# A change to a kernel

A Trainium2 kernel in Tile. Each change is traced through the code before it is run; then its result is given, and at the end why.

## The inputs

From the reference program:

~~~python
D_MODEL = 1024
BATCH = 1
SEQ = 512
DEPTH = 2
CHUNK = 64
N_A_LAYERS = DEPTH // 2
N_B_LAYERS = DEPTH - N_A_LAYERS
GMLP_BLOCK = 128
GMLP_WIDTH = D_MODEL
GMLP_GROUPS = 8
GMLP_GROUP_DIM = GMLP_WIDTH // GMLP_GROUPS
N_HEADS = 16
HEAD_DIM = D_MODEL // N_HEADS
LEFT_CHUNKS = 8
BAND = (LEFT_CHUNKS + 1) * CHUNK
PAD = LEFT_CHUNKS * CHUNK
REL_CLIP = 128
REL_SIZE = 2 * REL_CLIP + 1
D_FF = ((8 * D_MODEL // 3 + 127) // 128) * 128
CONV_WIDTH = 3
EPS = 1e-6
NEG_INF = -1e30
DEPTH_2 = 1
HEAD_DIM_2 = 64
FOX_HEADS = D_MODEL // 2 // HEAD_DIM_2
RWKV_HEADS = D_MODEL // 2 // HEAD_DIM_2
FOX_WIDTH = FOX_HEADS * HEAD_DIM_2
RWKV_WIDTH = RWKV_HEADS * HEAD_DIM_2
D_MIX = FOX_WIDTH + RWKV_WIDTH
Q_BLOCK = 128
RMS_EPS = 1e-6
LNX_EPS = 64e-5
DECAY_LORA = max(32, int(round(1.8 * D_MODEL ** 0.5 / 32)) * 32)
ICLR_LORA = max(32, int(round(1.8 * D_MODEL ** 0.5 / 32)) * 32)
GATE_LORA = max(32, int(round(0.6 * D_MODEL ** 0.8 / 32)) * 32)
FOX_COLS = sum(FOX_SPLITS)
def setup_inputs(seed=0):
    out = dict(first_inputs(seed))
    for name, value in second_inputs(seed + 1).items():
        if name != "x":
            out[name + "_2"] = value
    return out
def setup_inputs(seed=0):
    import zlib
    import numpy as np
    out = dict(_drawn_inputs(seed))
    spreads = {}
    factors = {'kv_norm_g': 3.061,
     'b_norm_g': 5.455,
     'norm1_g_2': 3.347,
     'fox_qn_g_2': 7.299,
     'fox_kn_g_2': 8.0,
     'fox_on_g_2': 18.885,
     'rw_decay_up_2': 8.0,
     'rw_a0_2': 3.077,
     'rw_iclr_up_2': 3.083,
     'rw_lnx_g_2': 21.804,
     'rw_lnx_b_2': 24.329,
     'final_g_2': 7.917,
     'norm2_g_2': 3.243}
    for name, (base, spread) in spreads.items():
        noise = np.random.default_rng([zlib.crc32(name.encode()), seed]).standard_normal(out[name].shape)
        drawn = base * np.exp(spread * noise) if base else spread * noise
        out[name] = __import__('jax').numpy.asarray(drawn.astype(out[name].dtype))
    for name, factor in factors.items():
        out[name] = (out[name] * factor).astype(out[name].dtype)
    return out
~~~

## The kernel

This version passes the check below. Parts that the changes do not touch are left out, as marked.

~~~python
from contextlib import ExitStack
import collections
import concourse.bass as bass
import concourse.tile as tile
from concourse import mybir
F32 = mybir.dt.float32
F32R = mybir.dt.float32r
BF16 = mybir.dt.bfloat16
I32 = mybir.dt.int32
AF = mybir.ActivationFunctionType
ALU = mybir.AluOpType
AX = mybir.AxisListType
# ... lines 13 to 17 left out
NT = S // 128
DFF = 2816
NEG = -1e30
class Builder:
# ... lines 22 to 26 left out
    def mark(self, name):
        pass
    def pool(self, **kw):
        if kw.get("space") is not DRAM:
            kw["reuse_waits"] = "tile"
        return self.tc.tile_pool(**kw)
# ... lines 33 to 38 left out
    def split(self, src, name="sp", pool=None):
# ... lines 40 to 42 left out
        nc.scalar.copy(hi, src)
        nc.vector.tensor_sub(lo, src, hi)
        return hi, lo
    def split_scaled(self, src, col, name="sg"):
        nc = self.nc
        hi, lo = self.op(name=name + "h"), self.op(name=name + "l")
        nc.scalar.activation(hi, src, AF.Copy, scale=col)
        nc.vector.scalar_tensor_tensor(lo, src, col, hi, op0=ALU.mult, op1=ALU.subtract)
# ... lines 51 to 77 left out
    def dense(self, w, krow0, xs, c0, cn, evac, gw=512, gain=None):
# ... lines 79 to 81 left out
        while g0 < cn:
            gn = min(gw, cn - g0)
            nm = -(-gn // 128)
            ps = [self.ps.tile([128, S], F32, name="mm", tag="mm") for _ in range(nm)]
            for (k0, kn) in self.ksplit(nk, gn):
                wt = self.weights(w, krow0 + k0, kn, c0 + g0, gn, gain)
                for m in range(nm):
                    mc = min(128, gn - m * 128)
                    for k in range(kn):
                        wh, wl = wt[k]
                        xh, xl = xs[k0 + k]
                        cols = slice(m * 128, m * 128 + mc)
# ... lines 94 to 100 left out
    def dense_tok(self, w, xs, c0, evac, gain=None, early=None):
        nc = self.nc
        nk = len(xs)
        ps = [self.ps.tile([128, 512], F32, name="mm", tag="mm") for _ in range(NT)]
        for (k0, kn) in self.ksplit(nk, 512):
            wt = early.pop(0) if early else self.weights(w, k0, kn, c0, 512, gain)
            for t in range(NT):
                tt = slice(t * 128, t * 128 + 128)
# ... lines 109 to 123 left out
    def sumsq(self, src, acc, first):
        nc = self.nc
        if first:
            nc.scalar.activation(acc, src, AF.Square)
        else:
            sq = self.t("sq")
            nc.scalar.activation(sq, src, AF.Square)
# ... lines 131 to 133 left out
        ps = self.ps.tile([128, S], F32, name="rs", tag="rs", bufs=1)
        nc.tensor.matmul(ps, self.ones, acc, start=True, stop=True)
# ... lines 136 to 167 left out
    def setup(self, keep):
        self.mark("setup")
# ... lines 170 to 179 left out
        ps = self.ps.tile([128, S], F32, name="rp", tag="mm")
# ... lines 181 to 213 left out
    def params(self):
# ... lines 215 to 218 left out
        for i in (0, 3):
            ps = self.ps.tile([128, S], F32, name="rp", tag="mm")
# ... lines 221 to 232 left out
    def load_x(self):
        self.mark("load_x")
# ... lines 235 to 257 left out
    def gmlp(self):
        self.mark("gmlp")
# ... lines 260 to 282 left out
        for h in range(2):
            ps = self.ps.tile([128, S], F32, name="wT", tag="mm")
# ... lines 285 to 291 left out
        nc.vector.reduce_sum(vr[:, 0], vss.rearrange("p (t h) -> p t h", h=2), axis=AX.X)
# ... lines 293 to 317 left out
    def zeros(self):
        nc = self.nc
        self.xdr = self.dram.tile([8 * NT, 128, 2, 128], F32, name="xdr")
# ... lines 321 to 323 left out
    def zero_part(self, i):
        nc = self.nc
        if i < NT:
            z = lambda n: self.zt[:, None, :].to_broadcast([128, n, 256])
            nc.sync.dma_start(self.xdr[8 * i:8 * i + 8].rearrange("i s o t -> s i (o t)"), z(8))
            nc.sync.dma_start(self.racc[1][i * 128:(i + 1) * 128].rearrange("s (a d) -> s a d", a=4), z(4))
    def ffn(self, l):
        self.mark(f"ffn{l}")
# ... lines 332 to 385 left out
    def rel_tile(self, m):
        nc, sk = self.nc, self.relsk
        pitch = 128 * 512 + 512
        T = self.relT[m % 2]
# ... lines 390 to 394 left out
    def attn_v(self):
        self.mark("attn_v")
# ... lines 397 to 406 left out
    def attn_qko(self):
        self.mark("attn_qk")
# ... lines 409 to 433 left out
        def halves(j):
            return [slice(64 * x, 64 * x + 64) for x in (j, 1 - j)]
# ... lines 436 to 474 left out
        def scores(m, i, js):
            W = (i + 1) * 128
# ... lines 477 to 479 left out
            pS = self.ps2.tile([128, S], F32, name="pS", tag="pS")[:, :n * W].rearrange("p (j w) -> p j w", j=n)
            for x, j in enumerate(js):
                for y in range(2):
                    nc.tensor.matmul(pS[:, x], Q[m][j][y][:, i * 128:(i + 1) * 128], K[m][j][:, :W], start=y == 0, stop=y == 1)
            st = self.misc.tile([128, 3, 2], F32, name="st", tag="st", bufs=8)
            P = self.t("P")[:, :n * W].rearrange("p (j w) -> p j w", j=n)
            for x, j in enumerate(js):
                nc.vector.tensor_tensor_reduce(pS[:, x], pS[:, x], T[m][j][:, S - W:], 1.0, 3e38, op0=ALU.add, op1=ALU.min,
# ... lines 488 to 495 left out
        def transposed(m, i, js, P, st):
            W = (i + 1) * 128
            pT = self.ps2.tile([128, S], F32, name="pT", tag="pT", bufs=1)
            for x in range(len(js)):
                for k in range(i + 1):
                    c = slice(x * W + k * 128, x * W + k * 128 + 128)
                    nc.tensor.transpose(pT[:, c], P[:, x, k * 128:(k + 1) * 128], self.ident)
            t = self.t("PT")
            nc.scalar.copy(t[:, :len(js) * W], pT[:, :len(js) * W])
            for x, j in enumerate(js):
                PT[m, i, j] = t[:, x * W:x * W + W]
# ... lines 507 to 521 left out
        def column(wt, m, evac):
            ps = self.ps.tile([128, S], F32, name="mm", tag="mm")
# ... lines 524 to 528 left out
        def projections():
            qk, w = {}, {}
            gw = 384
            def get(m):
                if m < KD:
                    c = slice(128 * m, 128 * m + 128)
# ... lines 535 to 541 left out
            for m in range(KD):
                yield from column(qk[m][0], m, ev_k)
                yield from column(qk[m][1], m, ev_q)
# ... lines 545 to 547 left out
            self.mark("attn_o")
            self.new_acc()
            for g0 in range(0, 1024, gw):
                n = min(gw, 1024 - g0) // 128
                ps = [self.ps.tile([128, S], F32, name="mm", tag="mm") for _ in range(n)]
# ... lines 553 to 570 left out
        with tc.manual_schedule(engines={E.PE, E.DVE, E.Activation}):
# ... lines 572 to 574 left out
            for n in range(len(units) + 2):
# ... lines 576 to 583 left out
                if 0 < n <= len(units):
                    transposed(*units[n - 1], *P.pop(n - 1))
# ... lines 586 to 603 left out
    def ada_part(self, i):
# ... lines 605 to 615 left out
        ps = self.ps.tile([128, S], F32, name="adaT", tag="mm")
        for j in range(4):
            nc.tensor.transpose(ps[:, j * 128:(j + 1) * 128], acc[:, j * 128:(j + 1) * 128], self.ident)
        nc.vector.reduce_sum(self.mod[:, 4 * i:4 * i + 4], ps.rearrange("p (j k) -> p j k", j=4), axis=AX.X)
# ... lines 620 to 630 left out
    def final_norm1(self):
        self.mark("final_norm1")
# ... lines 633 to 643 left out
        G = self.gains("norm1_g_2", 1)
        f, _ = self.cols["final_norm_g"]
        nc.vector.tensor_mul(G, G, self.colt[:, f:f + KD])
        sh = self.mod[:, 0:KD]
        out = []
        for k in range(KD):
            t = self.t("nm")
            nc.vector.scalar_tensor_tensor(t, self.hT[k], G[:, k:k + 1], y, op0=ALU.mult, op1=ALU.mult)
# ... lines 652 to 694 left out
    def head_sums(self, src, tag, bufs=2):
        ps = self.ps.tile([128, S], F32, name="hs", tag=tag, bufs=bufs)
        self.nc.tensor.matmul(ps, self.blk, src, start=True, stop=True)
        return ps
    def mixed(self, i, ps, dst, n=128):
# ... lines 700 to 707 left out
        ps = self.mmps()
        self.zmm(ps, wt, n, xs or self.xs, range(KD))
        evac(ps)
    def wpiece(self, cols, w):
# ... lines 712 to 714 left out
        raw, hi, lo = (self.zw.tile([128, KD, 128], F32 if i == 0 else F32R, name=x, tag=x, bufs=2)
                       for i, x in enumerate(("zraw", "zhi", "zlo")))
# ... lines 717 to 721 left out
        self.zlo.tensor_sub(lo[:, :, :n], raw[:, :, :n], hi[:, :, :n])
        return hi, lo
    def zmm(self, ps, wt, n, xs, ks, first=True, last=True):
# ... lines 725 to 731 left out
    def mmps(self):
        tag, bufs = self.mmtags[self.nmm % len(self.mmtags)]
        self.nmm += 1
        return self.ps.tile([128, S], F32, name="mm", tag=tag, bufs=bufs)
    def rwkv_lora(self, R):
        self.mark("rwkv_lora")
        nc, a = self.nc, self.a
        self.dup = R.tile([128, 512], F32, name="dup")
        nc.scalar.dma_start(self.dup[0:64], a["rw_decay_up_2"][0])
        nc.scalar.dma_start(self.dup[64:128], a["rw_iclr_up_2"][0])
        self.twd = R.tile([128, S], F32, name="twd")
        self.tad = R.tile([128, S], F32, name="tad")
# ... lines 744 to 746 left out
        def ev(ps):
            wa = R.tile([128, S], F32, name="wa", tag="k")
# ... lines 749 to 751 left out
        def ev0(ps):
            t = R.tile([128, S], F32, name="gd", tag="kk")
            self.mixed(13, ps, t)
            nc.scalar.activation(self.sgd[0], t, AF.Sigmoid)
        def ev1(ps):
            t = R.tile([128, S], F32, name="gd", tag="sq")
            self.mixed(14, ps, t, 32)
            nc.scalar.activation(self.sgd[1][:32], t[:32], AF.Sigmoid)
            self.fox_gates(ps, R)
# ... lines 761 to 763 left out
    def rwkv_pair(self, m, R):
        self.mark(f"rwkv_pair{m}")
        nc = self.nc
        sl = slice(m * 128, m * 128 + 128)
        col = lambda n: self.col(n, m)
        T = lambda n, b=1: R.tile([128, S], F32, name=n, tag=n, bufs=b)
        c4 = lambda t: t.rearrange("p (c t) -> p c t", c=NT)
        def out(i, t):
            nc.sync.dma_start(self.fd[m, :, :, i, :].rearrange("c f t -> f c t"), c4(t))
        ps = self.ps.tile([128, S], F32, name="lw", tag="rk", bufs=2)
        nc.tensor.matmul(ps, self.dup[:, sl], self.twd, start=True, stop=True)
        s = T("s", 2)
        nc.scalar.activation(s, ps, AF.Sigmoid, bias=col("rw_w0_2"))
        ps = self.ps.tile([128, S], F32, name="la", tag="rk", bufs=2)
        nc.tensor.matmul(ps, self.dup[:, sl], self.tad, start=True, stop=True)
        ah = T("ah", 2)
        nc.scalar.activation(ah, ps, AF.Sigmoid, bias=col("rw_a0_2"))
        cs = T("cs", 2)
        nc.vector.tensor_tensor_scan(cs, self.scan_mask, s, 0.0, op0=ALU.mult, op1=ALU.add)
        F = self.F[m]
        mid = self.z2.tile([128, NT, 1], F32, name=f"mid{m}")
        nc.vector.tensor_copy(mid, c4(cs)[:, :, 63:64])
        nc.vector.tensor_sub(F, c4(cs)[:, :, 127], mid[:, :, 0])
        nc.vector.tensor_add(F[:, 0:NT - 1], F[:, 0:NT - 1], mid[:, 1:, 0])
        nc.scalar.activation(F, F, AF.Exp, scale=-self.E05)
        nc.vector.tensor_sub(c4(cs), c4(cs), mid.to_broadcast([128, NT, 128]))
        nc.gpsimd.tensor_sub(s, cs, s)
        Em = T("Em", 2)
        nc.scalar.activation(Em, cs, AF.Exp, scale=self.E05)
        nc.scalar.activation(cs, cs, AF.Exp, scale=-self.E05)
        nc.scalar.activation(s, s, AF.Exp, scale=-self.E05)
        Ep, Ex = cs, s
        k = T("k")
        self.zdense(((self.RW0 + 512 + 128 * m, 128),), lambda ps: self.mixed(4 + m, ps, k))
        kk, sq = T("kk"), T("sq")
        nc.scalar.activation(kk, k, AF.Copy, scale=col("rw_k_k_2"))
        nc.scalar.activation(sq, kk, AF.Square)
        hs = self.head_sums(sq, "rk")
        xe, y, n1 = T("xe"), T("y"), T("n1")
        nc.vector.tensor_scalar(xe, hs, 1e-24, None, op0=ALU.max)
        self.newton_rsqrt(xe, y, n1, sq)
        nc.vector.tensor_mul(kk, kk, y)
        at, bt, kt, kn = T("at"), T("bt"), T("kt"), T("kn")
        nc.vector.scalar_tensor_tensor(at, kk, -1.0, Ex, op0=ALU.mult, op1=ALU.mult)
        out(1, at)
        nc.gpsimd.tensor_mul(kk, kk, ah)
        nc.vector.tensor_mul(bt, kk, Em)
        out(2, bt)
        BP = self.BP
        for j in range(2):
            nc.gpsimd.tensor_copy(BP[j][64 * j:64 * j + 64], bt[64 * j:64 * j + 64])
        for c in range(NT):
            cc = slice(c * 128, c * 128 + 128)
            pg = self.ps.tile([128, 2, 128], F32, name="pg", tag="rk", bufs=2)
            for j in range(2):
                nc.tensor.matmul(pg[:, j], BP[j][:, cc], at[:, cc], start=True, stop=True)
            g = R.tile([128, 2, 128], F32, name="g", tag="g", bufs=2)
            nc.vector.tensor_mul(g, pg, self.mS[:, None, :].to_broadcast([128, 2, 128]))
            nc.sync.dma_start(self.gab[:, c, 2 * m:2 * m + 2, :], g)
        nc.scalar.activation(kn, ah, AF.Identity, scale=col("rw_k_a_2"), bias=self.cols2[:, 16 + m:17 + m])
        nc.vector.tensor_mul(kn, kn, k)
        nc.vector.tensor_mul(kt, kn, Em)
        out(3, kt)
        r, rt, rk, v = T("r"), T("rt"), T("rk"), T("v")
        self.zdense(((self.RW0 + 128 * m, 128),), lambda ps: self.mixed(m, ps, r))
        nc.vector.tensor_mul(rt, r, Ep)
        out(0, rt)
        nc.vector.scalar_tensor_tensor(rk, r, col("rw_r_k_2"), kn, op0=ALU.mult, op1=ALU.mult)
        self.zdense(((self.RW0 + 1024 + 128 * m, 128),), lambda ps: self.mixed(8 + m, ps, v))
        out(4, v)
        hs = self.head_sums(rk, "rk")
        nc.vector.tensor_mul(rk, hs, v)
        nc.sync.dma_start(self.svd[m], rk)
# ... lines 837 to 843 stand in the diff
            nc.sync.dma_start(L[32 * b:32 * b + 32],
                              self.gab[32 * b:32 * b + 32, :, :, 32 * b:32 * b + 32].rearrange("s c h t -> (c h) s t"))
        nc.gpsimd.memset(X, 0.0)
        nc.gpsimd.memset(X.rearrange("p a b -> p (a b)")[:, 0:1024:33], 1.0)
        tmp = pool.tile([128, 512], F32, name="soltmp")
        for t in range(1, 16):
            p = tmp[:, :2 * t * t].rearrange("p (b j s) -> p b j s", b=2, j=t)
            nc.vector.tensor_mul(p, Xd[:, :, :t, :t], Ld[:, :, :t, t][:, :, None, :].to_broadcast([128, 2, t, t]))
            nc.vector.reduce_sum(Xd[:, :, :t, t], p, axis=AX.X)
        for t in range(16, 32):
            p = tmp[:, :16 * t].rearrange("p (j s) -> p j s", j=16)
            nc.vector.tensor_mul(p, X[:, :16, :t], L[:, :t, t][:, None, :].to_broadcast([128, 16, t]))
# ... lines 856 to 865 stand in the diff
        def z(n, shape, b):
            ts = [W.tile(shape, F32, name=f"{n}{i}") for i in range(b)]
            for t in ts:
                nc.gpsimd.memset(t, 0.0)
            return ts
        self.gz = z("gz", [128, 2, 2, 128], 2)
        self.pad = z("pad", [128, 2, 2, 128], 2)
# ... lines 873 to 899 stand in the diff
            nc.scalar.copy(Z[B], pz[B])
# ... lines 901 to 911 stand in the diff
        for j, A, B in blocks[:2]:
            nc.vector.tensor_add(xx[A, :, 0, B], px[A], xx[A, :, 0, B])
            nc.vector.tensor_add(xx[B, :, 1, A], px[B], xx[B, :, 1, A])
        yield 0.22, 0.0
        G = []
        for j in range(2):
            pg = bank("pgg", 3)
# ... lines 919 to 938 stand in the diff
            nc.tensor.matmul(pr, AT, P, start=True, stop=False)
# ... lines 940 to 953 stand in the diff
            pp = bank("pp", 1)[:, 0]
            nc.tensor.matmul(pp, Kt, V, start=True, stop=False)
            nc.tensor.matmul(pp, Bt, U, start=False, stop=True)
            f = self.F[p][:, c:c + 1]
        py = bank("py", 1)[:, 0]
        if c:
            nc.tensor.matmul(py, P, RT, start=True, stop=False)
        for j in range(2):
            r = slice(64 * j, 64 * j + 64)
            nc.tensor.matmul(py[r], V[:, r], G[j][:, 1], start=c == 0, stop=False)
            nc.tensor.matmul(py[r], U[:, r], G[j][:, 0], start=False, stop=True)
        nc.scalar.copy(self.YT[p][:, cc], py)
        if c < NT - 1:
            if c == 0:
                nc.vector.scalar_tensor_tensor(P, pp, f, self.blk, op0=ALU.mult, op1=ALU.mult)
            else:
                nc.vector.tensor_add(P, pp, P)
                nc.vector.scalar_tensor_tensor(P, P, f, self.blk, op0=ALU.mult, op1=ALU.mult)
        yield 1.3, 0.0
    def rwkv_out(self, m, W):
        self.mark(f"rwkv_out{m}")
        nc = self.nc
        yt = self.YT[m]
        T = lambda n, b=1: self.fox.tile([128, S], F32, name=n, tag=n, bufs=b)
        sv, d, sq = (T(n, 2) for n in ("zv", "zq", "zk"))
        xe, y, n1 = (T(n) for n in ("xe", "y", "n1"))
        nc.sync.dma_start(sv, self.svd[m])
        mean = self.head_sums(yt, "rk", 3)
        nc.vector.scalar_tensor_tensor(d, mean, -1.0 / 64, yt, op0=ALU.mult, op1=ALU.add)
        nc.scalar.activation(sq, d, AF.Square)
        yield 0.86, 1.8
        var = self.head_sums(sq, "rk", 3)
        nc.vector.tensor_scalar(xe, var, 1.0 / 64, 64e-5, op0=ALU.mult, op1=ALU.add)
        self.newton_rsqrt(xe, y, n1, sq)
        nc.vector.tensor_mul(d, d, y)
        nc.vector.scalar_tensor_tensor(d, d, self.col("rw_lnx_g_2", m), sv, op0=ALU.mult, op1=ALU.add)
        yield 0.86, 0.0
        pg = self.ps.tile([128, S], F32, name="pgate", tag="rk", bufs=3)
        sl = slice(m * 128, m * 128 + 128)
        nc.tensor.matmul(pg, self.gup[0][:, sl], self.sgd[0], start=True, stop=False)
        nc.tensor.matmul(pg, self.gup[1][:32, sl], self.sgd[1][:32], start=False, stop=True)
        nc.vector.scalar_tensor_tensor(yt, d, self.col("rw_lnx_b_2", m), pg, op0=ALU.add, op1=ALU.mult)
        self.ys[4 + m] = self.split(yt, "ys")
        yield 1.7, 0.0
    def fox_gates(self, ps, R):
        nc, a = self.nc, self.a
        fb = self.z2.tile([128, 1], F32, name="fb")
        r = slice(32, 40)
        nc.scalar.dma_start(fb[r], a["fox_forget_b_2"].rearrange("l h -> h l"))
        scr = self.foxscr
        sg, x, e, on, cu = (R.tile([128, S], F32, name=n, tag=n) for n in ("xe", "y", "n1", "r", "v"))
        nc.scalar.activation(sg[32:56], ps[32:56], AF.Sigmoid)
        nc.sync.dma_start(scr[0:24], sg[32:56])
        nc.vector.tensor_scalar(x[r], ps[r], fb[r], None, op0=ALU.add)
        nc.scalar.activation(e[r], x[r], AF.Abs)
        nc.scalar.activation(e[r], e[r], AF.Exp, scale=-1.0)
        nc.scalar.activation(e[r], e[r], AF.Ln, bias=1.0)
        nc.vector.scalar_tensor_tensor(x[r], x[r], 0.0, e[r], op0=ALU.min, op1=ALU.subtract)
        nc.vector.memset(on[r], 1.0)
        nc.vector.tensor_tensor_scan(cu[r], on[r], x[r], 0.0, op0=ALU.mult, op1=ALU.add)
        nc.scalar.dma_start(scr[24:32], cu[r])
        nc.vector.tensor_scalar(e[r], cu[r], -1.0, None, op0=ALU.mult)
        nc.scalar.dma_start(scr[32:40], e[r])
    def fox_setup(self):
        nc = self.nc
        self.qa = [self.fox.tile([128, 2, S], F32, name=f"qa{i}") for i in range(2)]
        self.ka = [self.fox.tile([128, 2, S], F32, name=f"ka{i}") for i in range(2)]
        for t in self.qa + self.ka:
            nc.gpsimd.memset(t[64:66], 1.0)
    def fox_z(self, m):
        self.mark(f"fox_z{m}")
        nc = self.nc
        scr = self.foxscr
        T = lambda n, b=1: self.fox.tile([128, S], F32, name=n, tag=n, bufs=b)
# ... lines 1028 to 1041 left out
        sg = self.sgm[m] = T("sgm", 4)
# ... lines 1043 to 1050 left out
        self.zs[m] = zk, zq, zv
    def fox_qkv(self, m):
        self.mark(f"fox_qkv{m}")
        nc = self.nc
        scr = self.foxscr
        T = lambda n, b=1: self.fox.tile([128, S], F32, name=n, tag=n, bufs=b)
        qa, ka = self.qa[m % 2], self.ka[m % 2]
        zk, zq, zv = self.zs.pop(m)
        def normed(z, dst, gcol):
            sq, xe, y, n1 = T("sq"), T("xe"), T("y"), T("n1")
            nc.scalar.activation(sq, z, AF.Square)
            hs = self.head_sums(sq, "fs")
            nc.vector.tensor_scalar(xe, hs, 1.0 / 64, 1e-6, op0=ALU.mult, op1=ALU.add)
            self.newton_rsqrt(xe, y, n1, sq)
            for j in range(2):
                r = slice(64 * j, 64 * j + 64)
# ... lines 1067 to 1072 left out
        yield 0.9, 0.9
        pv = self.ps.tile([128, S], F32, name="pv", tag="fs", bufs=2)
        for t in range(NT):
            nc.tensor.transpose(pv[:, t * 128:(t + 1) * 128], zv[:, t * 128:(t + 1) * 128], self.ident)
        vn = self.vn[m] = T("vn", 2)
        nc.scalar.copy(vn, pv)
        yield 0.5, 0.0
    def fox_att(self, m, W):
        self.mark(f"fox_att{m}")
        nc = self.nc
        T = lambda n, b=1: W.tile([128, S], F32, name=n, tag=n, bufs=b)
        qa, ka, vn = self.qa[m % 2], self.ka[m % 2], self.vn[m]
        ot = W.tile([128, NT, 2, 64], F32, name="ot", tag="ot", bufs=2)
        pO, st = {}, {}
        before = None
        for i, j in [(i, j) for i in range(NT) for j in range(2)] + [(None, None)]:
            if i is not None:
                n = (i + 1) * 128
                if j == 0:
                    st[i] = self.z2.tile([128, 3, 2], F32, name="st", tag="st", bufs=8)
                pS = self.ps.tile([128, S], F32, name="pS", tag="fs", bufs=2)
                nc.tensor.matmul(pS[:, :n], qa[0:66, j, i * 128:(i + 1) * 128], ka[0:66, j, :n], start=True, stop=True)
                nc.vector.tensor_add(pS[:, n - 128:n], pS[:, n - 128:n], self.cmask)
                nc.vector.tensor_reduce(st[i][:, 0, j:j + 1], pS[:, :n], axis=AX.X, op=ALU.max, negate=True)
                P = T("P", 2)
                nc.scalar.activation(P[:, :n], pS[:, :n], AF.Exp, bias=st[i][:, 0, j:j + 1], accum_out=st[i][:, 1, j:j + 1])
                yield 0.22 * (i + 1), 0.0
            if before:
                b, bj, bP = before
                if bj == 0:
                    pO[b] = self.ps.tile([128, 2, 64], F32, name="pO", tag="pO", bufs=1)
                pT = self.ps.tile([128, S], F32, name="pT", tag="pT", bufs=1)
                for k in range(b + 1):
                    nc.tensor.transpose(pT[:, k * 128:(k + 1) * 128], bP[:, k * 128:(k + 1) * 128], self.ident)
                PT = T("PT", 2)
                nc.scalar.copy(PT[:, :128 * (b + 1)], pT[:, :128 * (b + 1)])
                yield 0.11 * (b + 1), 0.9
                for k in range(b + 1):
                    nc.tensor.matmul(pO[b][:, bj], PT[:, k * 128:(k + 1) * 128], vn[:, k * 128 + 64 * bj:k * 128 + 64 * bj + 64],
                                     start=k == 0, stop=k == b)
                if bj:
                    nc.vector.reciprocal(st[b][:, 2], st[b][:, 1])
                    nc.vector.tensor_mul(ot[:, b], pO[b], st[b][:, 2, :, None].to_broadcast([128, 2, 64]))
                yield 0.11 * (b + 1), 0.0
            before = (i, j, P)
        yield 0.0, 2.5
        o8 = ot.rearrange("p i j d -> p (i j) d")
        sq = T("osq")
        nc.scalar.activation(sq, ot.rearrange("p i j d -> p (i j d)"), AF.Square)
        ms = self.z2.tile([128, 4, 8], F32, name="ms", tag="ms", bufs=2)
        nc.vector.reduce_sum(ms[:, 0], sq.rearrange("p (a d) -> p a d", d=64), axis=AX.X)
        nc.vector.tensor_scalar(ms[:, 0], ms[:, 0], 1.0 / 64, 1e-6, op0=ALU.mult, op1=ALU.add)
        self.newton_rsqrt(ms[:, 0], ms[:, 1], ms[:, 2], ms[:, 3])
        nc.vector.tensor_mul(o8, o8, ms[:, 1, :, None].to_broadcast([128, 8, 64]))
        pt = self.ps.tile([128, S], F32, name="foT", tag="fs", bufs=2)
        for t in range(NT):
            nc.tensor.transpose(pt[:, t * 128:(t + 1) * 128], ot[:, t].rearrange("p j d -> p (j d)"), self.ident)
        y = T("yf")
        nc.vector.scalar_tensor_tensor(y, pt, self.col("fox_on_g_2", m), self.sgm[m], op0=ALU.mult, op1=ALU.mult)
        self.ys[m] = self.split(y, "ys")
        yield 0.5, 0.0
    def weave(self, *streams):
        now, ready = 0.0, [0.0] * len(streams)
        live = list(range(len(streams)))
        after = {}
        while live:
            free = [i for i in live if i not in after or after[i]()]
            i = next((i for i in free if ready[i] <= now), None)
            if i is None:
# ... lines 1142 to 1148 stand in the diff
                live.remove(i)
                continue
            if callable(r):
                after[i] = r
# ... lines 1153 to 1163 stand in the diff
        for m in range(4):
            yield lambda: m in self.vn
            yield from self.fox_att(m, W)
            self.nfox = m + 1
    def fox_zs(self):
        for m in range(2, 4):
            yield from self.fox_z(m)
    def fox_qkvs(self):
        for m in range(1, 4):
            yield lambda: m in self.zs and self.nfox > m - 2
            yield from self.fox_qkv(m)
    def rwkv_outs(self, W):
        yield lambda: len(self.sgm) == 4
        self.gup = [self.fox.tile([128, S], F32, name=f"gup{i}", tag=f"mixb{i}") for i in range(2)]
        self.nc.scalar.dma_start(self.gup[0], self.a["rw_gate_up_2"][0, 0:128])
        self.nc.scalar.dma_start(self.gup[1][:32], self.a["rw_gate_up_2"][0, 128:160])
        for m in range(4):
            yield lambda: self.ndone > 12 + m
            yield from self.rwkv_out(m, W)
    def mix_begin(self):
        nc = self.nc
        wt = []
        for m in range(2):
            yield lambda: len(self.vn) == 4
            wt.append(self.wpiece(((128 * m, 128),), "w_out_2"))
        ps = []
        for k in self.KORDER:
            yield lambda: self.ys[k] is not None
            if not ps:
                ps = [self.mmps() for _ in range(2)]
            yield 0.0, 3.0
            for m in range(2):
                self.zmm(ps[m], wt[m], 128, self.ys, (k,), k == self.KORDER[0], k == self.KORDER[-1])
            yield 1.3, 0.0
        for m in range(2):
            self.mix_add(m, ps[m])
    KORDER = (0, 1, 2, 4, 5, 3, 6, 7)
    SOLVE = 44.0
    ATT = 46.0
    def mixing(self):
        tc, nc, a = self.tc, self.nc, self.a
        dr = lambda n, shape: self.dram.tile(shape, F32, name=n)
        self.gab = dr("gab", [128, NT, 8, 128])
        self.foxscr = dr("foxscr", [40, S])
        self.fd = dr("fd", [4, NT, 128, 5, 128])
        self.svd = dr("svd", [4, 128, S])
        self.nmm, self.mmtags = 0, (("mm", 2),)
        self.nsc = self.ndone = self.nfox = 0
        self.ys = [None] * 8
        self.mixstack = ExitStack()
        with self.pool(name="fps", bufs=1, space=PSUM) as self.ps, self.pool(name="ftmp", bufs=11) as self.tmp:
            self.xs = self.final_norm1()
        self.zw = self.mixstack.enter_context(self.pool(name="zw", bufs=1, side=self.RIGHT))
        self.zlo = nc.vector
        zs = ExitStack()
        zright = lambda n, b=1: zs.enter_context(self.pool(name=n, bufs=b, side=self.RIGHT))
# ... lines 1220 to 1226 stand in the diff
        self.YT = [self.z2.tile([128, S], F32, name=f"yt{m}") for m in range(4)]
        with self.pool(name="rp", bufs=1) as R:
            self.BP = [R.tile([128, S], F32, name=f"BP{j}") for j in range(2)]
            for j in range(2):
                nc.gpsimd.memset(self.BP[j][64 * (1 - j):64 * (1 - j) + 64], 0.0)
            self.rwkv_lora(R)
            for m in range(4):
                self.rwkv_pair(m, R)
            for m in range(2):
                for _ in self.fox_z(m):
                    pass
                if m == 0:
# ... lines 1239 to 1251 stand in the diff
        with ExitStack() as ms:
            pool = lambda name, b=1, **kw: ms.enter_context(self.pool(name=name, bufs=b, **kw))
            self.mo, self.er = pool("mo"), pool("er", self.NER)
            self.psg = pool("psg", space=PSUM)
            with self.pool(name="mp", bufs=1) as self.mp, self.pool(name="otmp", bufs=4) as self.tmp:
                self.keep_rstd = self.mp
                lg = self.t("lg")
                with self.pool(name="ps", bufs=4, space=PSUM) as self.ps, \
                        self.pool(name="pst", bufs=1, space=PSUM) as self.pst:
                    self.moe_consts()
                    self.mix_out()
                    self.dump_h("x2")
                    nc.scalar.copy(lg[:64], self.pr[:64])
                self.mixstack.close()
                self.xp = pool("xp", side=self.RIGHT)
                self.xt = [[self.xp.tile([128, D], F32R, name=f"xt{t}{c}") for c in "hl"] for t in range(NT)]
                self.mj = pool("mj", side=self.RIGHT)
                self.psx = pool("psx", 2, space=PSUM)
                with self.pool(name="mq", bufs=1) as self.mq, self.pool(name="prp", bufs=3, space=PSUM) as self.ps:
                    self.moe_prep(lg)
            self.eh, self.my, self.mx = pool("eh", self.NEH), pool("my"), pool("mx")
            self.psy = pool("psy", 2, space=PSUM)
            self.moe()
            self.overflow()
            self.finish()
    NER = 8
    NEH = 10
    def mix_out(self):
        self.mark("mix_out")
        nc = self.nc
        self.new_acc()
        self.early = {}
        pr = self.pr = self.pst.tile([128, S], F32, name="pr", tag="pr")
        def router(m):
            nc.tensor.matmul(pr[:64], self.rwg[:, m], self.hT[m], start=m == 0, stop=m == KD - 1)
        def ev(m, ps):
            if ps is not None:
                self.mix_add(m, ps)
            if m == 0:
                nc.scalar.activation(self.acc, self.hT[m], AF.Square)
            else:
                sq = self.t("sq")
                nc.scalar.activation(sq, self.hT[m], AF.Square)
                (nc.vector if m == KD - 1 else nc.gpsimd).tensor_add(self.acc, self.acc, sq)
            if m == 4:
                self.router_consts()
                for i in range(4):
                    router(i)
            elif m > 4:
                router(m - 1)
            if m < 4:
                for i in (2 * m, 2 * m + 1):
                    if i < self.NER:
                        self.early[(i // 3, i % 3)] = self.piece(i // 3, i % 3, nc.scalar)
        for m in range(KD):
            if m < 2:
                ev(m, None)
            else:
                self.zdense(((128 * m, 128),), lambda ps: ev(m, ps), "w_out_2", self.ys)
        router(KD - 1)
    def mix_add(self, m, ps):
        self.nc.vector.scalar_tensor_tensor(self.hT[m], ps, self.mod[:, 16 + m:17 + m], self.hT[m], op0=ALU.mult, op1=ALU.add)
    NE, DE, TOPK, NG = 64, 256, 6, 8
    NSTAT = 4
    ONES, PAIRS, FOURS = 20, 28, 16
    CAPS = ((0, 4, 96), (4, 8, 128), (8, 12, 96), (12, 20, 80), (20, 36, 64), (36, 48, 48), (48, 64, 32))
    def moe_consts(self):
        nc = self.nc
        M = self.mo
# ... lines 1321 to 1323 left out
        tr = M.tile([128, 128], F32, name="slot")
# ... lines 1325 to 1330 left out
        self.slot = tr
        iota(self.slot, [[1, 128]])
        self.slot1 = M.tile([128, 128], F32, name="slot1")
        nc.gpsimd.tensor_scalar(self.slot1, self.slot, 1.0, None, op0=ALU.add)
# ... lines 1335 to 1369 left out
        pg = self.ps.tile([128, 128], F32, name="pg2", tag="mm", bufs=4)
# ... lines 1371 to 1379 left out
        G = self.gains("norm2_g_2", 4)
        self.dg = self.mp.tile([128, KD, 128], F32, name="dg")
        for k in range(KD):
            nc.gpsimd.tensor_scalar(self.dg[:, k], self.ident, G[:, k:k + 1], None, op0=ALU.mult)
# ... lines 1384 to 1388 left out
        nc.vector.tensor_mul(self.rwg, rw, G[:, :, None].to_broadcast([128, KD, 64]))
        self.rw = rw
    def router_consts(self):
        nc = self.nc
        pb = self.ps.tile([128, 64], F32, name="pb", tag="mm", bufs=4)
# ... lines 1394 to 1397 left out
    def moe_prep(self, lg):
        self.mark("moe_prep")
        nc, a = self.nc, self.a
        Q = self.mq
        pn = self.ps.tile([128, NT], F32, name="pn", tag="mm")
        pst = self.ps.tile([128, NT, 64], F32, name="pst", tag="mm")
# ... lines 1404 to 1441 left out
        pp = self.ps.tile([128, NT, 64], F32, name="pp", tag="mm")
# ... lines 1443 to 1449 left out
        for t in range(NT):
            hn = Q.tile([128, D], F32, name="hn", tag="hn", bufs=4)
            for h in range(2):
                ph = self.psg.tile([128, S], F32, name="ph", tag="px", bufs=2)
# ... lines 1454 to 1456 left out
                c = slice(h * 512, (h + 1) * 512)
# ... lines 1458 to 1465 left out
        nc.vector.reduce_sum(ws[:, 0], wts, axis=AX.X)
# ... lines 1467 to 1472 left out
        for b in range(n // 2):
            r = slice(2 * b, 2 * b + 2)
            self.slots(oh[b], vals[:, :, r], 2, 128, self.idx[:, r], self.wt[:, r])
        pc = self.ps.tile([128, 65], F32, name="pc", tag="mm")
# ... lines 1477 to 1480 left out
        pm, pw = (self.ps.tile([128, S], F32, name=n, tag="mm") for n in ("pm", "pw"))
        for src, dst in ((posu, pm), (wts, pw)):
            for t in range(NT):
                nc.tensor.transpose(dst[:64, t * 128:(t + 1) * 128], src[:, t], self.ident)
# ... lines 1485 to 1490 left out
        nc.vector.reduce_sum(rank, perm, axis=AX.X)
# ... lines 1492 to 1495 left out
        pe = self.ps.tile([128, 2, 64], F32, name="pe", tag="mm")
        for i, src in enumerate((self.pcol[:64], key[:, 65:66])):
            nc.tensor.matmul(pe[:, i], src.to_broadcast([64, 128]), perm, start=True, stop=True)
        pm, pw = (self.ps.tile([128, NT, 64], F32, name=n, tag="mm") for n in ("pm2", "pw2"))
        for src, dst in ((mT, pm), (wT, pw)):
            for t in range(NT):
                nc.tensor.matmul(dst[:, t], src[:64, t * 128:(t + 1) * 128], perm, start=True, stop=True)
# ... lines 1503 to 1507 left out
        for t in range(NT):
            xr = Q.tile([128, D], F32, name="xr", tag="hn", bufs=4)
            for h in range(2):
                ph = self.ps.tile([128, S], F32, name="ph", tag="mm")
# ... lines 1512 to 1515 left out
    def overflow_list(self):
# ... lines 1517 to 1532 left out
        for i, src in enumerate((bc(self.eid[:, 0]), bc(self.slot[:, 0:64]), self.thr)):
            nc.vector.scalar_tensor_tensor(v, c, self.pcol, src, op0=ALU.is_equal, op1=ALU.mult, accum_out=col[:, i:i + 1])
            nc.vector.tensor_scalar(d[:, i], self.ident, col[:, i:i + 1], None, op0=ALU.mult)
        pd = self.psg.tile([128, 3, 128], F32, name="pd", tag="px", bufs=2)
# ... lines 1537 to 1541 left out
    def overflow(self):
        self.mark("overflow")
        tc, nc = self.tc, self.nc
        M = self.mo
        why = "made on the chip from counts: within these bounds by construction"
# ... lines 1547 to 1596 left out
    def batch_slots(self, b):
        rs = self.units[2 * b] + self.units[2 * b + 1]
        n, r = len(rs), slice(rs[0], rs[-1] + 1)
        u = slice(2 * b, 2 * b + 2)
# ... lines 1601 to 1604 left out
    def piece(self, e, i, eng=None):
# ... lines 1606 to 1613 left out
        if i < 2:
            r = self.raw().rearrange("p (k n) -> p k n", k=4)
            for w, c in ((wg, 0), (wu, 256)):
                eng.dma_start(r[:, :, c:c + 256], at(w, slice(i * 512, i * 512 + 512)).rearrange("(k p) n -> p k n", p=128))
        else:
            r = self.raw().rearrange("p (k n) -> p k n", k=2)
            eng.dma_start(r, at(wd, slice(0, 256)).rearrange("(k p) n -> p k n", p=128))
# ... lines 1621 to 1642 left out
    def rows(self, rhs, h, whole):
# ... lines 1644 to 1648 left out
        for q in range(2):
            for i in range(len(x)):
                px = self.psg.tile([128, 2, 256], F32, name="px", tag="px", bufs=2)
                for f in range(2):
                    k = 4 * h + 2 * q + f
                    ops = [(self.xt[t][p], oh) for t, oh in rhs for p in ((0, 1) if whole else (i,))]
                    for j, (xt, oh) in enumerate(ops):
                        nc.tensor.matmul(px[:, f, :n], xt[:, k * 128:(k + 1) * 128], oh,
                                         start=j == 0, stop=j == len(ops) - 1)
                dst = x[i][:, 2 * q:2 * q + 2, :n]
                if i == 0:
                    nc.scalar.copy(dst, px[:, :, :n])
                else:
                    nc.vector.tensor_copy(dst, px[:, :, :n])
# ... lines 1663 to 1694 left out
    def down(self, job):
# ... lines 1696 to 1699 left out
        for h in range(2):
            c = slice(h * 512, h * 512 + 512)
            py = self.psy.tile([128, 512], F32, name="py", tag="py")
# ... lines 1703 to 1719 left out
    def moe(self):
        self.mark("moe")
# ... lines 1722 to 1810 left out
    def finish(self):
        self.mark("finish")
# ... lines 1813 to 1816 left out
        for t in range(NT):
            r = self.raw()[:, :D]
            j = self.big("rj")
            rows = slice(t * 128, t * 128 + 128)
# ... lines 1821 to 1885 left out
def kernel(**inputs):
    import numpy as np
    import concourse.bacc as bacc
    from concourse.bass_utils import run_bass_kernel_spmd
# ... lines 1890 to 1900 left out
~~~

## The check

Each version is built for the chip and then run in the instruction-level simulator with its race detector on. The run must end, and the outputs must be finite and agree with the reference within bounds. A version can fail by a data race, a semaphore race, a deadlock, NaN or inf, wrong values, a read of memory that it has not written, or a refusal by the build. The simulator fills memory that was never written with NaN and refuses most reads of bytes that still belong to an earlier tile. Tile gives a tile its slot at its first write; tiles of one tag take their slots in the order in which the code first writes them, while other ready work may be reordered; a deadlock over slots is found when the kernel is built.

## Change 1, to the kernel above

~~~diff
--- before.py
+++ after.py
@@ -837,7 +837,8 @@
     def solve(self, pool):
         self.mark("solve")
         nc = self.nc
-        L, X = (pool.tile([128, 33, 32], F32, name=n) for n in "LX")
+        XL = pool.tile([128, 2, 33, 32], F32, name="XL")
+        X, L = XL[:, 0], XL[:, 1]
         Ld, Xd = (x.rearrange("p a b -> p (a b)").rearrange("p (b q) -> p b q", b=2)[:, :, :512].rearrange("p b (j s) -> p b j s", s=32) for x in (L, X))
         L, X = L[:, :32], X[:, :32]
         for b in range(4):
@@ -856,10 +857,10 @@
             nc.vector.reduce_sum(X[:, :16, t], p, axis=AX.X)
         nc.vector.tensor_copy(L, X.rearrange("p a b -> p b a"))
         for u0, u1 in ((0, 8), (8, 32)):
-            for o, src in ((0, X), (1, L)):
-                for b in range(4):
-                    bb = slice(32 * b, 32 * b + 32)
-                    (nc.sync if b % 2 else nc.scalar).dma_start(self.xdr[u0:u1, bb, o, bb], src[32 * b + u0:32 * b + u1])
+            for b in range(4):
+                bb = slice(32 * b, 32 * b + 32)
+                for o in range(2):
+                    nc.sync.dma_start(self.xdr[u0:u1, bb, o, bb], XL[32 * b + u0:32 * b + u1, o, :32])
     def rwkv_step_setup(self, W):
         self.mark("rwkv_step_setup")
         nc = self.nc
@@ -873,27 +874,28 @@
         self.Z = z("Z", [128, 2, 32], 2)
         self.Z2 = z("Z2", [128, 2, 64], 2)
         self.P = z("P", [128, 128], 4)
-    def rwkv_unit(self, c, p, W):
+    def rwkv_front(self, c, p, W, W2):
         self.mark(f"ck{c}{p}")
         nc = self.nc
         u = 4 * c + p
         cc = slice(c * 128, c * 128 + 128)
         bank = lambda n, k: self.ps.tile([128, k, 128], F32, name=n, tag="rk", bufs=3)
-        ft = W.tile([128, 5, 128], F32, name="ft", tag="ft", bufs=2)
+        ft = W.tile([128, 5, 128], F32, name="ft", tag="ft", bufs=3)
         nc.sync.dma_start(ft, self.fd[p, c])
         RT, AT = ft[:, 0], ft[:, 1]
         pad, gz, Z, Z2 = (t[u % 2] for t in (self.pad, self.gz, self.Z, self.Z2))
         for j in range(2):
             r = slice(64 * j, 64 * j + 64)
             nc.sync.dma_start(pad[r, j], self.fd[p, c, r, 2:4])
-        xx = W.tile([128, 2, 2, 128], F32, name="xx", tag="xx", bufs=2)
+        xx = W.tile([128, 2, 2, 128], F32, name="xx", tag="xx", bufs=3)
         h = slice(2 * p, 2 * p + 2)
         nc.sync.dma_start(xx, self.xdr[8 * c + 2 * p:8 * c + 2 * p + 2].rearrange("h s o t -> s h o t"))
         for a, b, o in ((0, 32, 0), (64, 96, 0), (0, 64, 1)):
             n = b - a
             nc.sync.dma_start(gz[a:b, :, o, b:b + n], self.gab[a:b, c, h, b:b + n])
         blocks = [(j, slice(64 * g, 64 * g + 32), slice(64 * g + 32, 64 * g + 64)) for j in range(2) for g in range(2)]
-        pz = bank("pz", 1)[:, 0, :64].rearrange("p (j t) -> p j t", j=2)
+        mg = self.ps.tile([128, 3, 2, 64], F32, name="mg", tag="mg", bufs=1)
+        pz, px = mg[:, 0, :, :32], mg[:, 0, :, 32:]
         for j, A, B in blocks:
             nc.tensor.matmul(pz[B, j], gz[:, j, 0, B], xx[:, j, 1, A], start=True, stop=True)
         for j, A, B in blocks[:2]:
@@ -901,11 +903,9 @@
         pt = bank("pt", 3)
         for i, f in enumerate((4, 2, 3)):
             nc.tensor.transpose(pt[:, i], ft[:, f], self.ident)
-        tm = W.tile([128, 3, 128], F32, name="tm", tag="tm", bufs=2)
+        tm = W2.tile([128, 3, 128], F32, name="tm", tag="tm", bufs=3)
         nc.scalar.copy(tm, pt)
         yield 0.54, 0.7
-        V, Bt, Kt = tm[:, 0], tm[:, 1], tm[:, 2]
-        px = bank("px", 1)[:, 0, :64].rearrange("p (j t) -> p j t", j=2)
         for j, A, B in blocks:
             nc.tensor.matmul(px[A, j], Z[:, j], xx[:, j, 0, B], start=True, stop=True)
             nc.tensor.matmul(px[B, j], xx[:, j, 0, B], Z[:, j], start=True, stop=True)
@@ -919,20 +919,26 @@
             nc.tensor.matmul(pg[:, 0], pad[:, j, 0], RT, start=True, stop=True)
             nc.tensor.matmul(pg[:, 1], pad[:, j, 1], RT, start=True, stop=True)
             nc.tensor.matmul(pg[:, 2], pad[:, j, 1], AT, start=True, stop=True)
-            g = W.tile([128, 3, 128], F32, name="gg", tag="gg", bufs=4)
+            g = W2.tile([128, 3, 128], F32, name="gg", tag="gg", bufs=6)
             nc.vector.tensor_mul(g, pg, self.mSI)
             G.append(g)
             yield 0.66, 0.3 * j
-        pz = bank("pz2", 1)[:, 0].rearrange("p (j t) -> p j t", j=2)
+        pz, px = mg[:, 1], mg[0:64, 2]
         for j in range(2):
             nc.tensor.matmul(pz[64:128, j], gz[:, j, 1, 64:128], xx[:, j, 1, 0:64], start=True, stop=True)
         nc.scalar.copy(Z2[64:128], pz[64:128])
         yield 0.22, 0.7
-        px = bank("px3", 1)[0:64, 0].rearrange("p (j t) -> p j t", j=2)
         for j in range(2):
             nc.tensor.matmul(px[:, j], Z2[:, j], xx[:, j, 0, 64:128], start=True, stop=True)
         nc.vector.tensor_add(xx[0:64, :, 0, 64:128], px, xx[0:64, :, 0, 64:128])
         yield 0.22, 0.0
+        self.front[u] = RT, AT, tm, G, xx
+    def rwkv_back(self, c, p, W2):
+        nc = self.nc
+        cc = slice(c * 128, c * 128 + 128)
+        bank = lambda n, k: self.ps.tile([128, k, 128], F32, name=n, tag="rk", bufs=3)
+        RT, AT, tm, G, xx = self.front.pop(4 * c + p)
+        V, Bt, Kt = tm[:, 0], tm[:, 1], tm[:, 2]
         P = self.P[p]
         pr = bank("pr", 1)[:, 0]
         if c:
@@ -940,14 +946,14 @@
         for j in range(2):
             r = slice(64 * j, 64 * j + 64)
             nc.tensor.matmul(pr[:, r], G[j][:, 2], V[:, r], start=c == 0, stop=c == 0 or j == 1)
-        R = W.tile([128, 128], F32, name="R", tag="R", bufs=2)
+        R = W2.tile([128, 128], F32, name="R", tag="R", bufs=2)
         nc.scalar.copy(R, pr)
         yield 0.65, 0.6
         pu = bank("pu", 1)[:, 0]
         for j in range(2):
             r = slice(64 * j, 64 * j + 64)
             nc.tensor.matmul(pu[:, r], xx[:, j, 0], R[:, r], start=True, stop=True)
-        U = W.tile([128, 128], F32, name="U", tag="U", bufs=2)
+        U = W2.tile([128, 128], F32, name="U", tag="U", bufs=2)
         nc.vector.tensor_copy(U, pu)
         yield 0.43, 0.6
         if c < NT - 1:
@@ -1142,7 +1148,7 @@
                 i = min(free, key=lambda i: ready[i])
                 now = ready[i]
             after.pop(i, None)
-            self.mark("uaqzom"[i])
+            self.mark("bfaqzom"[i])
             try:
                 r = next(streams[i])
             except StopIteration:
@@ -1153,11 +1159,17 @@
             else:
                 now += r[0]
                 ready[i] = now + r[1]
-    def rwkv_units(self, W):
+    def rwkv_fronts(self, W, W2):
         yield 0.0, self.SOLVE
         for c in range(NT):
             for p in range(4):
-                yield from self.rwkv_unit(c, p, W)
+                yield lambda: 4 * c + p - self.ndone < 3
+                yield from self.rwkv_front(c, p, W, W2)
+    def rwkv_backs(self, W2):
+        for c in range(NT):
+            for p in range(4):
+                yield lambda: 4 * c + p in self.front
+                yield from self.rwkv_back(c, p, W2)
                 self.ndone += 1
     def fox_rest(self, W):
         yield 0.0, self.ATT
@@ -1220,7 +1232,7 @@
         self.z2, self.fox = zright("z2"), zright("fox")
         self.zps = ExitStack()
         self.ps = self.zps.enter_context(self.pool(name="zps", bufs=1, space=PSUM))
-        self.vn, self.sgm, self.zs = {}, {}, {}
+        self.vn, self.sgm, self.zs, self.front = {}, {}, {}, {}
         self.consts2(self.z2)
         self.fox_setup()
         self.F = [self.z2.tile([128, NT], F32, name=f"F{m}") for m in range(4)]
@@ -1239,13 +1251,15 @@
                     for _ in self.fox_qkv(m):
                         pass
         self.zps.close()
-        self.mmtags, self.zlo = (("mm", 1), ("fs", 2)), nc.gpsimd
+        self.mmtags, self.zlo = (("fs", 2),), nc.gpsimd
         self.ps = self.zps.enter_context(self.pool(name="zps2", bufs=1, space=PSUM))
         with self.pool(name="ck", bufs=1) as W:
             with self.pool(name="sol", bufs=1) as sol:
                 self.solve(sol)
-            self.rwkv_step_setup(W)
-            self.weave(self.rwkv_units(W), self.fox_rest(W), self.fox_qkvs(), self.fox_zs(), self.rwkv_outs(W), self.mix_begin())
+            with self.pool(name="ck2", bufs=1) as W2:
+                self.rwkv_step_setup(W)
+                self.weave(self.rwkv_backs(W2), self.rwkv_fronts(W, W2), self.fox_rest(W), self.fox_qkvs(),
+                           self.fox_zs(), self.rwkv_outs(W), self.mix_begin())
         self.zps.close()
         zs.close()
         self.mmtags, self.zlo = (("mm", 4),), nc.vector
~~~

### Trace

1. The diff, in order.
- `solve`: L and X become halves of one tile `XL` [128,2,33,32]. The `xdr` stores all go to the sync queue.
- `rwkv_unit` becomes `rwkv_front`: `ft` and `xx` get 3 slots. pz and px move into `mg` [128,3,2,64], tag mg, 1 slot. `tm` (3 slots) and `gg` (6 slots) come from pool W2. The results go into `self.front[u]`.
- `rwkv_back` pops them. R and U move to W2.
- `weave`: seven mark letters for seven streams.
- `rwkv_fronts` and `rwkv_backs` have waits on `ndone` and on `front`.
- `mmtags` for zps2 changes from `(("mm", 1), ("fs", 2))` to `(("fs", 2),)`. Pool ck2 is added.

2. Solve: does the new layout change any element? `XL[:, 0]` is 33*32 = 1056 contiguous floats per partition. The flat view over p, its split into two runs of 528 and its cut to 512 are the same as for separate tiles. The memset of X covers rows 0..31, and the diagonal write at stride 33 covers 32 ones. L is loaded by DMA, then rewritten by `tensor_copy(L, X.rearrange(...))` before the stores. The source `XL[32*b+u0:32*b+u1, o, :32]` and the destination `xdr[u0:u1, bb, o, bb]` are both [n,32,32]. Row 32 is not stored. This closes, and Tile orders the later DRAM reads after these stores.

3. PSUM total. The old zps2 tags are mm 1, fs 2, rk 3, pO 1, pT 1, which is 8 banks. The new ones are mg 1, fs 2, rk 3, pO 1, pT 1, also 8. `mg` takes 3*2*64*4 = 1536 bytes, within one 2 KiB bank. No printed tile of this stage still uses tag mm, since `mmps` follows `mmtags`.

4. Does `mg` mix accumulation groups? Every matmul into it is start and stop together. The Trainium skill's PSUM page says `first_mm` clears bits over the bank but leaves the data, so earlier pz and px data stay. pz[B] is written before `scalar.copy(Z[B], pz[B])`, and the j=1 blocks use columns of their own. px is columns 32..63 of each j in part 0, a separate range. Parts 1 and 2 are written before their reads. Engine accesses to the one bank are ordered by Tile's bank-level tracking. One slot suffices because fronts run one after another. Closed.

5. Front window. `yield lambda: 4 * c + p - self.ndone < 3`: u=0,1,2 may start with ndone=0. u=3 needs ndone=1, so back 0 has been emitted and the readers of ft, xx, tm and the two gg tiles of unit 0 are in the code before the fourth tile's first write. With gg, 6 slots are three units. u=15 needs ndone=13, which frees unit 12. The back takes its handles under the same names before any use: RT, AT, tm, G, xx. The last xx change, on rows 0:64, is before `self.front[u] = ...`. pad, gz, Z and Z2 alternate by u%2 and are used only in the front. Closed.

6. Back: P for pair p goes from c to c+1 in order, since backs are serial. pr, pu, pp and py are rk tiles. pp is read after py is written, with both live beside at most one further rk tile. A front tile pt or pgg is written and read within the front before its yield, so it does not hold a slot across a back piece. rwkv_out also consumes each of its rk tiles before it yields. Closed.

7. Now `mmtags`. `mix_begin` holds two accumulators: `ps = [self.mmps() for _ in range(2)]`, then for each k in KORDER (0,1,2,4,5,3,6,7) a `zmm` into both. They are read only by `mix_add` after k=7. Before the change two consecutive `mmps` calls alternate tags, so one is mm and one is fs, and one fs slot stays for others. After it, `self.nmm % 1` is 0 and both are fs, whose bufs is 2. Both slots are then held from the k=0 matmuls to the end.

8. Who else needs fs in that span? `fox_att` writes `pS = self.ps.tile(..., tag="fs", bufs=2)` eight times per pair, and finally `foT`, also fs. `fox_qkv` uses fs too. Can `mix_begin` start before all of these end? It waits for `len(self.vn) == 4`. vn[3] comes from fox_qkv(3), which waits for `self.nfox > m - 2`, hence nfox >= 2, and not for pairs 2 or 3 to end. fox_att(3) itself waits for `m in self.vn`, so all of it follows vn[3]. Its nine fs tiles come after the moment that frees `mix_begin`. ys[0] has long been set, because nfox >= 2.

9. Does low priority keep mix_begin away until foT of pair 3? It is the last stream in `weave`, yet it is taken whenever no earlier one has ready <= now. Its lambda yields cost no time, so one gap carries it through two wpieces to the allocation, then `yield 0.0, 3.0`. One gap at least 3.0 later emits the k=0 matmuls.
For fox_att(3), each transposed block yields a 0.9 pause (8 of them), and `yield 0.0, 2.5` comes before foT. Back pauses are 0.6 twice per unit and front pauses are 0.7, 0.3 and 0.7. rwkv_outs pauses 1.8 after its first part, and before that it is blocked until ndone > 12. Fox streams make progress only in moments when both RWKV streams are idle or finished. The same kind of moment falling inside a 0.9 pause goes to mix_begin. KORDER also puts ys[3] after ys[4] and ys[5], the arrangement of a mix that is under way while pair 3 is unfinished. A schedule with no such gap across all of pair 3 is conceivable, since some yields are in omitted lines, but unlikely.

10. Follow it. Suppose mix_begin's k=0 matmuls are emitted, taking fs slots A and B once earlier pS tiles release them. The next pS of fox_att(2) or (3) is a first write of tag fs after them in code order. Its slot needs the release of ps[0], which follows `mix_add(0, ps[0])`. That follows the k=3 `zmm`, which reads ys[3], which comes from foT of pair 3, which needs that pS first. The cycle is closed within one tag. Tile finds this when it builds the kernel.

11. Weighing. The split of the RWKV unit holds: the riskiest of its accesses, the reuse of xx and gg at u=3, is closed by the `ndone` lambda. The swap of the mm bank for mg leaves two long-lived accumulators on the two fs slots that attention still needs. The forecast is a slot deadlock at build time. The remaining doubt is whether the weave happens to delay mix_begin's first write past the last foT.

Verdict before the run: it deadlocks (chance of passing: 14 in 100).

### Result

The version deadlocked.

~~~text
DeadlockException: Deadlock detected!
Tile zhi_12968 (needed by I-12971, InstTensorCopy from kernel.py::721) is waiting for a slot of tag 'zhi' (without tag= or offset=, a tile's tag is its name) of pool 'zw' (bufs=2); all of that tag's slots are held by zhi_12464, zhi_12470.
Tile zraw_13048 (needed by I-13051, InstDMACopy from kernel.py::719) is waiting for a slot of tag 'zraw' (without tag= or offset=, a tile's tag is its name) of pool 'zw' (bufs=2); all of that tag's slots are held by zraw_12967, zraw_13007.
Tile foT_12590 (needed by I-12591, InstMatmult from kernel.py::1135) is waiting for a slot of tag 'fs' of pool 'zps2' (bufs=2); all of that tag's slots are held by mm_12475, mm_12476.
If the tiles on a line above must be live at the same time, raise bufs= for their tag or give some of them another tag.
  line 1911, in kernel: with tile.TileContext(nc, schedule_with_timeline_sim=True) as tc:
~~~

## Trying a fix

Step 10 found this cycle. `mm_12475` and `mm_12476`, most likely `mix_begin`'s two accumulators, hold both `fs` slots of `zps2`; the blocked tile is `foT_12590`, not a `pS`. The `zhi` and `zraw` waits follow. The accumulators must be first written after pair 3's `foT`.

~~~diff
--- before.py
+++ after.py
@@ -1210,5 +1210,5 @@
         for m in range(2):
             self.mix_add(m, ps[m])
-    KORDER = (0, 1, 2, 4, 5, 3, 6, 7)
+    KORDER = (3, 0, 1, 2, 4, 5, 6, 7)
     SOLVE = 44.0
     ATT = 46.0
~~~

With 3 first, `mix_begin` waits for `ys[3]` before it calls `mmps`, so every `fs` tile of `fox_qkv` and `fox_att` precedes both accumulators in the code. The later RWKV pieces use `rk` and `mg`. The first and last flags follow `KORDER`, the eight terms stay the same and no memory is added. The changed order of the sum is harmless. What remains is a race or a wrong value elsewhere in the change that the deadlock hid. Chance of passing: 84 in 100.

The patched version passed the check.

The run confirms that the reordered `KORDER` removes the deadlock and that no second fault was hidden; the patched version was not run on a chip. The patch cures the fault. It gives up any overlap of the products for k = 0, 1, 2, 4 and 5 with pair 3's attention. Another place, untested, is `mix_begin` with one accumulator and `mix_out` taking over from m = 1, which leaves one `fs` slot free.

## Why change 1 failed

The deciding rule comes from the stated check: a tile takes its slot at its first write, and tiles of one tag are first written in code order. A later tile of a tag therefore cannot pass two accumulators that hold both slots until their last input. In the earlier passing kernel, `(("mm", 1), ("fs", 2))` gave one accumulator its own tag and left one `fs` slot for attention.

On a chip. The build stops while the instructions are being ordered, so no program exists and nothing reaches a chip.

The trace in hindsight. The forecast was right, and by the right cause. Steps 7, 8 and 10 decided it: two `fs` accumulators held across all of `KORDER`, a start condition that does not wait for the last pair, and the cycle through `ys[3]`. One detail of step 10 differs: the tile that stalls is `foT`, with the `pS` tiles before it already served. Step 9 rested on an estimate of the weave, partly over left-out yields; the result settles that doubt, since the accumulators did take their slots before that `foT`. The message does not name the pair of that `foT`; the cycle through `ys[3]` closes for pair 2 as for pair 3, since pair 3's attention comes after pair 2's `foT` in the code. The pause `yield 0.0, 2.5` just before `foT` is a likely gap, but the message does not show it. The patched version passed, so the split into fronts and backs, the `mg` bank and the new `XL` layout hold in this check, as the trace found.

To carry over. When long-lived accumulators are moved onto a tag that another interleaved stream uses, check that the slots left over serve every tile which that stream must still write before the accumulators' last input exists.
